# A change to a kernel

A Trainium2 kernel in Tile for eight cores. Each change is traced through the code before it is run; then its result is given, and at the end why.

## The inputs

From the reference program:

~~~python
D_MODEL = 1024
BATCH = 1
SEQ = 2048
DEPTH = 1
D_MIX = D_MODEL
GLA_WIDTH = D_MIX // 2
GLA_HEADS = 4
GLA_DK = GLA_WIDTH // 2 // GLA_HEADS
GLA_DV = GLA_WIDTH // GLA_HEADS
GLA_RANK = 16
GLA_TAU = 16.0
GLA_CHUNK = 64
DSA_WIDTH = D_MIX - GLA_WIDTH
DSA_HEADS = 8
DSA_DH = DSA_WIDTH // DSA_HEADS
DSA_PATTERN = ((128, 1), (512, 4), (2048, 16))
DSA_BLOCK = 128
REL_BUCKETS = 32
REL_MAX_DIST = 2048
D_FF = 4 * D_MODEL
EPS = 1e-6
NEG = -1e30
IN_SPLITS = (
    GLA_HEADS * GLA_DK,
    GLA_HEADS * GLA_DK,
    GLA_WIDTH,
    GLA_WIDTH,
    GLA_RANK,
    DSA_WIDTH,
    DSA_WIDTH,
    DSA_WIDTH,
)
D_IN = sum(IN_SPLITS)
kernel_name = "hymba_gla_dilated_swa_block"
_drawn_inputs = setup_float32
def setup_float32(seed: int = 0) -> dict:
    key = jax.random.key(0)
    ks = jax.random.split(key, 16)
    f32 = jnp.float32
    nrm = lambda k, shape, scale: jax.random.normal(k, shape, f32) * scale
    return {
        "x": jax.random.normal(ks[0], (BATCH, SEQ, D_MODEL), f32),
        "attn_norm_g": 1.0 + nrm(ks[1], (DEPTH, D_MODEL), 0.02),
        "w_in": nrm(ks[2], (DEPTH, D_MODEL, D_IN), D_MODEL ** -0.5),
        "gla_gate_w2": nrm(ks[3], (DEPTH, GLA_RANK, GLA_HEADS * GLA_DK), GLA_RANK ** -0.5),
        "gla_gate_b": nrm(ks[4], (DEPTH, GLA_HEADS * GLA_DK), 0.1),
        "gla_norm_g": 1.0 + nrm(ks[5], (DEPTH, GLA_WIDTH), 0.02),
        "rel_bias": nrm(ks[6], (REL_BUCKETS, DSA_HEADS), 0.1),
        "w_out": nrm(ks[7], (DEPTH, D_MIX, D_MODEL), D_MIX ** -0.5),
        "mlp_norm_g": 1.0 + nrm(ks[8], (DEPTH, D_MODEL), 0.02),
        "w_ff1": nrm(ks[9], (DEPTH, D_MODEL, D_FF), D_MODEL ** -0.5),
        "w_ff2": nrm(ks[10], (DEPTH, D_FF, D_MODEL), D_FF ** -0.5),
        "final_norm_g": 1.0 + nrm(ks[11], (D_MODEL,), 0.02),
    }
def setup_float32(seed=0):
    import zlib
    import numpy as np
    out = dict(_drawn_inputs(seed))
    spreads = {}
    factors = {'attn_norm_g': 2.97,
     'gla_gate_b': 3.05,
     'gla_norm_g': 6.558,
     'rel_bias': 6.869,
     'mlp_norm_g': 10.689,
     'final_norm_g': 7.989}
    for name, (base, spread) in spreads.items():
        noise = np.random.default_rng([zlib.crc32(name.encode()), seed]).standard_normal(out[name].shape)
        drawn = base * np.exp(spread * noise) if base else spread * noise
        out[name] = __import__('jax').numpy.asarray(drawn.astype(out[name].dtype))
    for name, factor in factors.items():
        out[name] = (out[name] * factor).astype(out[name].dtype)
    return out
def setup_inputs():
    return {k: jnp.asarray(v).astype(jnp.bfloat16) for k, v in setup_float32(0).items()}
~~~

## The kernel

This version passes the check below. Parts that the changes do not touch are left out, as marked.

~~~python
import math
import numpy as np
import ml_dtypes
import concourse.bass as bass
from concourse import mybir
BF = mybir.dt.bfloat16
F32 = mybir.dt.float32
ACT = mybir.ActivationFunctionType
ALU = mybir.AluOpType
AX = mybir.AxisListType
RG = [list(range(8))]
EPS = 1e-6
NEG = -1e30
DIL = (1, 4, 16)
def input_shard_spec():
    return {
        "x": (None, ("core_a", "core_b", "hbm"), None),
        "rel_bias": (None, ("core_a", "core_b", "hbm")),
    }
def _bucket(dist):
    max_exact = 16
    n = np.maximum(dist, 0)
    large = max_exact + (np.log(np.maximum(n, 1) / max_exact)
                         / math.log(2048 / max_exact) * (32 - max_exact)).astype(np.int32)
    large = np.minimum(large, 31)
    return np.where(n < max_exact, n, large).astype(np.int32)
def _consts():
    p = np.arange(128)
    cols = {}
    parts = []
    at = 0
    def add(name, a):
        nonlocal at
        a = np.asarray(a, np.float32)
        cols[name] = (at, at + a.shape[1])
        at += a.shape[1]
        parts.append(a)
# ... lines 38 to 48 left out
    add("z3", np.arange(144)[None, :] - 16 == 16 * (j % 8))
    add("z2", np.arange(132)[None, :] - 4 == 4 * (j % 32))
    add("m3", (j // 8) == np.arange(16)[None, :])
    add("m2", (j // 32) == np.arange(4)[None, :])
    return np.concatenate(parts, 1).astype(ml_dtypes.bfloat16), cols
def _onehot():
    vecs = []
    for d in DIL:
        x = np.arange(384)
        for s in (255 - x, x - 127):
            ok = (s >= 0) & (s <= 128)
            b = _bucket(np.where(ok, s, 0) * d)
            m = np.zeros((33, 384), np.float32)
            m[b, x] = ok
            m[32] = np.where(ok, 0.0, NEG)
            vecs.append(m)
    return np.concatenate(vecs, 1).astype(ml_dtypes.bfloat16)
def kernel(tc, ins, outs):
    nc = tc.nc
    out = outs[0]
    cnp, cc_ = _consts()
    cdram = nc.inline_tensor(cnp, name="kconst")
    ohdram = nc.inline_tensor(_onehot(), name="konehot")
    rk = np.zeros((8, 128, 8), np.float32)
    for r in range(8):
        rk[r] = (np.arange(8) < r)[None, :]
    rkdram = nc.inline_tensor(rk.astype(np.float32), name="krank")
    bdram = nc.dram_tensor("bias_vec", [6 * 384], BF)
    vdram = nc.dram_tensor("v_tok", [2048, 64], BF)
    from contextlib import ExitStack
    with ExitStack() as es:
        P = es.enter_context(tc.tile_pool(name="main", bufs=1))
        W = es.enter_context(tc.tile_pool(name="work", bufs=3))
        PS = es.enter_context(tc.tile_pool(name="ps", bufs=4, space=bass.MemoryType.PSUM))
        PO = es.enter_context(tc.tile_pool(name="po", bufs=1, space=bass.MemoryType.PSUM))
        RA = es.enter_context(tc.tile_pool(name="region", bufs=1))
# ... lines 85 to 87 left out
        def reg(r, shape, dt=BF, name=None, at=None):
            n = int(np.prod(shape[1:])) * sizes[dt]
            n = (n + 31) // 32 * 32
            if at is None:
                at = cur[r]
                cur[r] += n
            return RA.tile(shape, dt, name=name, offset=at)
        def slot(i):
            return A0 + 8192 * i if i < 6 else B0 + 8192 * (i - 6)
        def ps(dt=F32, shape=(128, 512)):
            return PS.tile(list(shape), dt, name="ps", tag="ps")
        pid = nc.sync.partition_id()
        xt = P.tile([128, 2, 1024], BF, name="xt")
        xv = ins["x"][0].rearrange("(t p) d -> p t d", p=128)
        for t in range(2):
            nc.sync.dma_start(out=xt[:, t, :], in_=xv[:, t, :])
        cb = P.tile([128, cnp.shape[1]], BF, name="cb")
        nc.sync.dma_start(out=cb[:], in_=cdram[:, :])
        def C(name):
            a, b = cc_[name]
            return cb[:, a:b]
        ident = C("id")
        gat = P.tile([128, 8], BF, name="gat")
        nc.scalar.dma_start(out=gat[:], in_=ins["attn_norm_g"][0].rearrange("(k p) -> p k", p=128),
                            allow_slow_non_contiguous=True)
        win = ins["w_in"][0].rearrange("(k p) c -> p k c", p=128)
        wqk = reg("A", [128, 8, 2, 512], BF, name="wqk")
        wv = reg("A", [128, 8, 512], BF, name="wv")
        wgqk = reg("A", [128, 8, 512], BF, name="wgqk")
        wgv = reg("A", [128, 8, 512], BF, name="wgv")
        wgr = reg("A", [128, 8, 512], BF, name="wgr")
        wgl = reg("A", [128, 8, 16], BF, name="wgl")
        for hh in range(2):
            for s in range(2):
                c0 = 1552 + 512 * s + 256 * hh
                nc.sync.dma_start(out=wqk[:, :, s, 256 * hh:256 * hh + 256], in_=win[:, :, c0:c0 + 256])
        nc.sync.dma_start(out=wv[:], in_=win[:, :, 2576:3088])
        nc.sync.dma_start(out=wgl[:], in_=win[:, :, 1536:1552])
        w2g = reg("B", [128, 256], BF, name="w2g")
        nc.vector.memset(w2g[:], 0.0)
        nc.scalar.dma_start(out=w2g[0:16, :], in_=ins["gla_gate_w2"][0])
        nc.scalar.dma_start(out=w2g[32:33, :], in_=ins["gla_gate_b"][0:1, :])
        nc.sync.dma_start(out=wgqk[:], in_=win[:, :, 0:512])
        nc.sync.dma_start(out=wgv[:], in_=win[:, :, 512:1024])
        nc.sync.dma_start(out=wgr[:], in_=win[:, :, 1024:1536])
        oh = reg("B", [64, 6 * 384], BF, name="oh", at=B0 + 57344)
        nc.vector.memset(oh[:], 0.0)
        nc.scalar.dma_start(out=oh[0:33, :], in_=ohdram[:, :])
        rel = P.tile([64, 1], BF, name="rel")
        nc.vector.memset(rel[:], 1.0)
        nc.scalar.dma_start(out=rel[0:32, :], in_=ins["rel_bias"][:, :], allow_slow_non_contiguous=True)
        bvec = reg("B", [1, 6 * 384], BF, name="bvec", at=B0 + 57344 + 4608)
        for b in range(6):
            pb = ps()
            nc.tensor.matmul(pb[0:1, 0:384], lhsT=rel[:], rhs=oh[:, 384 * b:384 * b + 384], start=True, stop=True)
            nc.vector.tensor_copy(bvec[:, 384 * b:384 * b + 384], pb[0:1, 0:384])
        nc.scalar.dma_start(out=bdram[:].rearrange("(o f) -> o f", o=1), in_=bvec[:])
        H = reg("B", [128, 6, 256], BF, name="H")
        hank = bass.AP(tensor=bdram, offset=0, ap=[[1, 128], [384, 6], [1, 256]])
        nc.scalar.dma_start(out=H[:], in_=hank)
        gg = P.tile([128, 4], BF, name="gg")
        nc.scalar.dma_start(out=gg[:], in_=ins["gla_norm_g"][0].rearrange("(k p) -> p k", p=128),
                            allow_slow_non_contiguous=True)
        gm = P.tile([128, 8], BF, name="gm")
        nc.scalar.dma_start(out=gm[:], in_=ins["mlp_norm_g"][0].rearrange("(k p) -> p k", p=128),
                            allow_slow_non_contiguous=True)
        gf = P.tile([128, 1024], BF, name="gf")
        nc.scalar.dma_start(out=gf[:], in_=ins["final_norm_g"][:].partition_broadcast(128))
        rmask = P.tile([128, 8], F32, name="rmask")
        nc.sync.dma_start(out=rmask[:], in_=rkdram[bass.ds(pid, 1), :, :].rearrange("a p r -> (a p) r"))
        epst = P.tile([128, 1], F32, name="epst")
        nc.vector.memset(epst[:], EPS)
        def rms(src, n, name):
            sq = W.tile([128, 1024], BF, name="sq", tag="sq", bufs=1)
            ss = W.tile([128, 1], F32, name="ss", tag="ss")
            nc.scalar.activation(sq[:, 0:n], src, ACT.Square, accum_out=ss[:])
            r = W.tile([128, 1], F32, name="rs", tag="rs")
            nc.scalar.activation(r[:], ss[:], ACT.Ln, scale=1.0 / n, bias=epst[:])
            nc.scalar.activation(r[:], r[:], ACT.Exp, scale=-0.5)
            return r
        nxT = reg("B", [128, 8, 256], BF, name="nxT")
        for t in range(2):
            r = rms(xt[:, t, :], 1024, "x")
            xn = W.tile([128, 1024], BF, name="xn", tag="xn", bufs=2)
            nc.vector.tensor_scalar(xn[:], xt[:, t, :], r[:], None, op0=ALU.mult)
            pt = ps(BF, (128, 8, 128))
            for k in range(8):
                nc.tensor.transpose(pt[:, k, :], xn[:, 128 * k:128 * k + 128], ident)
            nc.vector.tensor_tensor(out=nxT[:, :, 128 * t:128 * t + 128], in0=pt[:],
                                    in1=gat[:].unsqueeze(2).to_broadcast([128, 8, 128]), op=ALU.mult)
        qks = reg("B", [128, 8, 256], BF, name="qks")
        qk = reg("B", [128, 8, 256], BF, name="qk")
        for g in range(2):
            for s_ in range(2):
                pq = ps()
                for a in range(2):
                    j = 2 * g + a
# ... lines 185 to 187 left out
                for hh in range(2):
# ... lines 189 to 192 left out
                    else:
                        nc.vector.tensor_copy(dst, src)
        with tc.collective(replica_groups=RG, shared_outs=[qk[:]], sems=1) as cc:
            inc = cc.remote_dma_broadcast_einops(qk[:], qks[:], remote_sem=cc.sems[0],
                                                 rearrange="R p S f -> S p R f")
            cc.wait_inc(cc.sems[0], inc, acquire=[qk[:]])
        vs = reg("B", [128, 2, 512], BF, name="vs")
        for t in range(2):
            pv = ps()
            for k in range(8):
                nc.tensor.matmul(pv[:], lhsT=nxT[:, k, 128 * t:128 * t + 128], rhs=wv[:, k, :],
                                 start=(k == 0), stop=(k == 7))
            nc.vector.tensor_copy(vs[:, t, :], pv[:])
        vrecv = reg("B", [128, 8, 2, 64], BF, name="vrecv")
        with tc.collective(replica_groups=RG, shared_outs=[vrecv[:]], sems=1) as cc:
            inc = cc.remote_dma_broadcast_einops(vrecv[:], vs[:], remote_sem=cc.sems[0],
                                                 rearrange="R p t (S e) -> S p R t e")
            cc.wait_inc(cc.sems[0], inc, acquire=[vrecv[:]])
        nc.sync.dma_start(out=vdram[:, :].rearrange("(r t p) e -> p r t e", t=2, p=128), in_=vrecv[:])
        va = reg("B", [128, 3, 16, 128], BF, name="va")
        nc.gpsimd.memset(va[:, :, :, 64:128], 1.0)
        nc.gpsimd.tensor_copy(va[:, 0, :, 0:64], vrecv[:].rearrange("p r t e -> p (r t) e"))
        v2v = vdram[:, :].rearrange("(c i r) e -> i r c e", i=128, r=4)
        for rr in range(4):
            nc.sync.dma_start(out=va[:, 1, 4 * rr:4 * rr + 4, 0:64], in_=v2v[:, rr])
        nc.sync.dma_start(out=va[:, 2, :, 0:64], in_=vdram[:, :].rearrange("(i r) e -> i r e", r=16))
        pl = ps()
        for k in range(8):
            nc.tensor.matmul(pl[0:16, 0:256], lhsT=wgl[:, k, :], rhs=nxT[:, k, :], start=(k == 0), stop=(k == 7))
        glT = reg("B", [128, 256], BF, name="glT")
        nc.vector.memset(glT[:], 1.0)
        nc.vector.tensor_copy(glT[0:16, :], pl[0:16, 0:256])
        glog = reg("B", [128, 2, 256], BF, name="glog")
        pg = ps()
        for t in range(2):
            nc.tensor.matmul(pg[:, 256 * t:256 * t + 256], lhsT=glT[:, 128 * t:128 * t + 128], rhs=w2g[:],
                             start=True, stop=True)
        ga = W.tile([128, 512], F32, name="ga", tag="f512")
        nc.scalar.activation(ga[:], pg[:], ACT.Abs)
        nc.scalar.activation(ga[:], ga[:], ACT.Exp, scale=-1.0)
        nc.scalar.activation(ga[:], ga[:], ACT.Ln, bias=1.0)
        nc.vector.scalar_tensor_tensor(glog[:].rearrange("p t f -> p (t f)"), pg[:], 0.0, ga[:],
                                       op0=ALU.min, op1=ALU.subtract)
        gq = reg("B", [128, 2, 256], BF, name="gq")
        gk = reg("B", [128, 2, 256], BF, name="gk")
        gv = reg("B", [128, 2, 512], BF, name="gv")
        sg = reg("B", [128, 2, 512], BF, name="sg")
        for t in range(2):
            for nm, wt in (("qk", wgqk), ("v", wgv), ("r", wgr)):
                pj = ps()
                for k in range(8):
                    nc.tensor.matmul(pj[:], lhsT=nxT[:, k, 128 * t:128 * t + 128], rhs=wt[:, k, :],
                                     start=(k == 0), stop=(k == 7))
                if nm == "qk":
                    nc.vector.tensor_scalar(gq[:, t, :], pj[:, 0:256], 0.125, None, op0=ALU.mult)
                    nc.vector.tensor_copy(gk[:, t, :], pj[:, 256:512])
                elif nm == "v":
                    nc.scalar.copy(gv[:, t, :], pj[:])
                else:
                    e = W.tile([128, 512], F32, name="e", tag="f512")
                    nc.scalar.activation(e[:], pj[:], ACT.Exp, scale=-1.0)
                    nc.vector.tensor_scalar(e[:], e[:], 1.0, None, op0=ALU.add)
                    nc.vector.reciprocal(e[:], e[:])
                    nc.vector.tensor_tensor(out=sg[:, t, :], in0=pj[:], in1=e[:], op=ALU.mult)
        def cums(spec):
            pc = ps()
            for t in range(2):
                terms = spec[t]
                for n, (cn, src) in enumerate(terms):
                    nc.tensor.matmul(pc[:, 256 * t:256 * t + 256], lhsT=C(cn), rhs=glog[:, src, :],
                                     start=(n == 0), stop=(n == len(terms) - 1))
            return pc
        def expmul(pc, scale, src, name):
            e = W.tile([128, 512], F32, name="ex", tag="f512")
            nc.scalar.activation(e[:], pc[:], ACT.Exp, scale=scale)
            o = reg("B", [128, 2, 256], BF, name=name)
            nc.gpsimd.tensor_tensor(out=o[:].rearrange("p t f -> p (t f)"), in0=e[:],
                                    in1=src[:].rearrange("p t f -> p (t f)"), op=ALU.mult)
            return o
        pc = cums([[("rev", 0), ("ones16", 1)], [("rev", 1)]])
        keg = expmul(pc, 1.0, gk, "keg")
        pT = ps()
        for pr in range(2):
            for t in range(2):
# ... lines 277 to 283 left out
        nc.vector.tensor_copy(stv[64:128], pTv[64:128, :, 128:256])
        pD = ps()
        for t in range(2):
            for pr in range(2):
                c0 = pr * 4 + t * 2
                nc.tensor.matmul(pD[:, c0:c0 + 2], lhsT=glog[:, t, 128 * pr:128 * pr + 128], rhs=C("ch2"),
                                 start=True, stop=True)
        D = P.tile([128, 2, 4], F32, name="D")
        nc.scalar.activation(D[:].rearrange("p a c -> p (a c)"), pD[:, 0:8], ACT.Exp)
        Dt = P.tile([128, 2, 2], F32, name="Dt")
        nc.vector.tensor_tensor(out=Dt[:], in0=D[:, :, 0:2], in1=D[:, :, 2:4], op=ALU.mult)
        nc.vector.tensor_tensor(out=stsrc[:, 256:258].rearrange("p (a o) -> p a o", o=1), in0=Dt[:, :, 0:1], in1=Dt[:, :, 1:2],
                                op=ALU.mult)
        stall = reg("B", [128, 8, 264], BF, name="stall")
        with tc.collective(replica_groups=RG, shared_outs=[stall[:]], sems=1) as cc:
            inc = cc.remote_dma_broadcast_einops(stall[:], stsrc[:], remote_sem=cc.sems[0],
                                                 repeat="R p f -> S p R f")
            cc.wait_inc(cc.sems[0], inc, acquire=[stall[:]])
        kz0 = reg("B", [128, 2048], BF, name="kz0")
        kz1 = reg("B", [128, 2048], BF, name="kz1")
        nc.gpsimd.memset(kz0[64:128, :], 0.0)
        nc.gpsimd.memset(kz1[64:128, :], 0.0)
        nc.gpsimd.memset(kz1[64:65, :], 1.0)
        qkf = qk[:].rearrange("p r f -> p (r f)")
        nc.vector.tensor_copy(kz0[0:64, :], qkf[64:128, :])
        nc.scalar.copy(kz1[0:64, :], qkf[64:128, :])
        def tok(ap, b, blk, n=1):
            if b == 0:
                return ap[:, 128 * blk:128 * (blk + n)]
            if b == 1:
                r_, c_ = blk // 4, blk % 4
                v = ap.rearrange("p (i r) -> p r i", r=4)
                return v[:, r_, 128 * c_:128 * (c_ + n)]
            v = ap.rearrange("p (i r) -> p r i", r=16)
            return v[:, blk, 0:128]
        flip = C("flip")
        nm = P.tile([128, 48], BF, name="nm")
        def reduce_neg(outap, inap):
            nc.vector.tensor_reduce(out=outap, in_=inap, axis=AX.X, op=ALU.max, negate=True)
        def pass1_wide(b, blks):
            n = len(blks)
            pz = ps()
            nc.tensor.matmul(pz[:, 0:256 * n].rearrange("p (a f) -> p a f", a=n), lhsT=flip,
                             rhs=H[:, 2 * b, :].unsqueeze(1).to_broadcast([128, n, 256]),
                             start=True, stop=False, skip_group_check=True)
            for a, blk in enumerate(blks):
                nc.tensor.matmul(pz[:, 256 * a:256 * a + 256], lhsT=tok(qkf, b, blk), rhs=tok(kz0[:], b, blk - 1, 2),
                                 start=False, stop=(a == n - 1), skip_group_check=True)
            c0 = 16 * b + blks[0]
            st = (blks[1] - blks[0]) if n > 1 else 1
            reduce_neg(nm[:, c0:c0 + (n - 1) * st + 1:st], pz[:, 0:256 * n].rearrange("p (a f) -> p a f", a=n))
        def pass1_own(b, blks):
            n = len(blks)
            pz = ps()
            nc.tensor.matmul(pz[:, 0:128 * n].rearrange("p (a f) -> p a f", a=n), lhsT=flip,
                             rhs=H[:, 2 * b, 128:256].unsqueeze(1).to_broadcast([128, n, 128]),
                             start=True, stop=False, skip_group_check=True)
            for a, blk in enumerate(blks):
                nc.tensor.matmul(pz[:, 128 * a:128 * a + 128], lhsT=tok(qkf, b, blk), rhs=tok(kz0[:], b, blk, 1),
                                 start=False, stop=(a == n - 1), skip_group_check=True)
            c0 = 16 * b + blks[0]
            st = (blks[1] - blks[0]) if n > 1 else 1
            reduce_neg(nm[:, c0:c0 + (n - 1) * st + 1:st], pz[:, 0:128 * n].rearrange("p (a f) -> p a f", a=n))
# ... lines 347 to 357 left out
        ms2 = P.tile([128, 4, 4, 4], BF, name="ms2")
# ... lines 359 to 372 left out
        nM = P.tile([128, 16], BF, name="nM")
# ... lines 374 to 409 left out
        L = reg("B", [128, 3, 2, 256], BF, name="L")
# ... lines 411 to 428 left out
        Dm = P.tile([128, 8, 2], F32, name="Dm")
# ... lines 430 to 445 left out
        zero = P.tile([128, 128], BF, name="zero")
        nc.gpsimd.memset(zero[:], 0.0)
        ot = PO.tile([128, 2048], F32, name="ot", tag="po")
        for g in range(4):
            nc.tensor.matmul(ot[:, 512 * g:512 * g + 512], lhsT=zero[:], rhs=qkf[:, 0:512] if False else cb[:, 0:512],
                             start=True, stop=False, skip_group_check=True)
        def pv(b, blk, qblk, pt):
            if b == 2:
                v = ot[:].rearrange("p (i r) -> p r i", r=16)
                for g in range(4):
                    nc.tensor.matmul(v[:, qblk, 32 * g:32 * g + 32], lhsT=va[:, b, blk, :], rhs=pt[:, 32 * g:32 * g + 32],
                                     start=False, stop=False, skip_group_check=True)
            else:
                nc.tensor.matmul(tok(ot[:], b, qblk), lhsT=va[:, b, blk, :], rhs=pt, start=False, stop=False,
                                 skip_group_check=True)
        def pass2(b, items):
# ... lines 462 to 470 left out
            pt = W.tile([128, 512], BF, name="pt", tag="pt", bufs=4)
            nc.scalar.activation(pt[:, 0:w * n], pz[:, 0:w * n], ACT.Exp)
            for a, (blk, nq) in enumerate(items):
                if b == 0 and nq == 2 and blk % 4 != 3:
                    nc.tensor.matmul(ot[:, 128 * blk:128 * blk + 256], lhsT=va[:, b, blk, :], rhs=pt[:, w * a:w * a + 256],
                                     start=False, stop=False, skip_group_check=True)
                    continue
                for q_ in range(nq):
                    pv(b, blk, blk + q_, pt[:, w * a + 128 * q_:w * a + 128 * q_ + 128])
        for g in range(4):
            pass2(2, [(4 * g + a, 1) for a in range(4)])
# ... lines 482 to 491 left out
        for t in range(2):
            po = ps()
            first = True
            for h in range(4):
                nc.tensor.matmul(po[:, 128 * h:128 * h + 128], lhsT=atts[:, t, h, :], rhs=gv[:, t, 128 * h:128 * h + 128],
                                 start=first, stop=False, skip_group_check=True)
                first = False
            for pr in range(2):
                nc.tensor.matmul(po[:, 256 * pr:256 * pr + 256], lhsT=qgT[:, pr, 128 * t:128 * t + 128], rhs=Sb[:, pr, :],
                                 start=False, stop=False, skip_group_check=True)
            for cl in range(2):
                c = 2 * t + cl
                if c == 0:
                    continue
                for pr in range(2):
                    nc.tensor.matmul(po[64 * cl:64 * cl + 64, 256 * pr:256 * pr + 256],
                                     lhsT=qdT[:, pr, 64 * c:64 * c + 64], rhs=L[:, c - 1, pr, :],
                                     start=False, stop=True, skip_group_check=True)
            ssq = W.tile([128, 4], F32, name="ssq", tag="ssq")
            for h in range(4):
                junk = W.tile([128, 128], BF, name="junk", tag="junk")
                nc.scalar.activation(junk[:], po[:, 128 * h:128 * h + 128], ACT.Square, accum_out=ssq[:, h:h + 1])
            nc.scalar.activation(ssq[:], ssq[:], ACT.Ln, scale=1.0 / 128, bias=epst[:])
            nc.scalar.activation(ssq[:], ssq[:], ACT.Exp, scale=-0.5)
            for h in range(4):
                nc.vector.scalar_tensor_tensor(oa[:, t, 128 * h:128 * h + 128], po[:, 128 * h:128 * h + 128],
                                               ssq[:, h:h + 1], sg[:, t, 128 * h:128 * h + 128],
                                               op0=ALU.mult, op1=ALU.mult)
        oaT = reg("D", [128, 4, 256], BF, name="oaT")
        pt = ps(BF, (128, 4, 256))
        for t in range(2):
            for h in range(4):
                nc.tensor.transpose(pt[:, h, 128 * t:128 * t + 128], oa[:, t, 128 * h:128 * h + 128], ident)
        nc.vector.tensor_tensor(out=oaT[:], in0=pt[:], in1=gg[:].unsqueeze(2).to_broadcast([128, 4, 256]), op=ALU.mult)
        wo = P.tile([128, 8, 1024], BF, name="wo")
        wov = ins["w_out"][0].rearrange("(k p) d -> p k d", p=128)
        nc.sync.dma_start(out=wo[:, 0:4], in_=wov[:, 0:4])
        nc.sync.dma_start(out=wo[:, 4:8], in_=wov[:, 4:8])
        h1 = P.tile([128, 2, 1024], F32, name="h1")
        for t in range(2):
            for dh in range(2):
                pw = ps()
                for k in range(4):
                    nc.tensor.matmul(pw[:], lhsT=oaT[:, k, 128 * t:128 * t + 128], rhs=wo[:, k, 512 * dh:512 * dh + 512],
                                     start=(k == 0), stop=(k == 3))
                nc.vector.tensor_tensor(out=h1[:, t, 512 * dh:512 * dh + 512], in0=pw[:],
                                        in1=xt[:, t, 512 * dh:512 * dh + 512], op=ALU.add)
        ob = reg("D", [64, 8, 256], BF, name="ob")
        obf = ob[:].rearrange("p r f -> p (r f)")
        for g in range(4):
            rd = W.tile([64, 512], F32, name="rd", tag="rd", bufs=1)
            nc.vector.reciprocal(rd[:], ot[64:128, 512 * g:512 * g + 512])
            nc.vector.tensor_tensor(out=obf[:, 512 * g:512 * g + 512], in0=ot[0:64, 512 * g:512 * g + 512], in1=rd[:],
                                    op=ALU.mult)
        obr = reg("D", [64, 8, 256], BF, name="obr")
        with tc.collective(replica_groups=RG, shared_outs=[obr[:]], sems=1) as cc:
            inc = cc.remote_dma_broadcast_einops(obr[:], ob[:], remote_sem=cc.sems[0],
                                                 rearrange="R p S f -> S p R f")
            cc.wait_inc(cc.sems[0], inc, acquire=[obr[:]])
        obT = reg("D", [128, 4, 256], BF, name="obT")
        obrv = obr[:].rearrange("p (j two) f -> p two j f", two=2)
        nc.vector.tensor_copy(obT[0:64], obrv[:, 0])
        nc.gpsimd.tensor_copy(obT[64:128], obrv[:, 1])
        w1v = ins["w_ff1"][0].rearrange("(k p) f -> p k f", p=128)
        w2v = ins["w_ff2"][0].rearrange("(k p) f -> p k f", p=128)
        FW = W
        h2 = h1
        hT = P.tile([128, 8, 256], BF, name="hT")
        for t in range(2):
            for dh in range(2):
                pw = ps()
                for k in range(4):
                    nc.tensor.matmul(pw[:], lhsT=obT[:, k, 128 * t:128 * t + 128], rhs=wo[:, 4 + k, 512 * dh:512 * dh + 512],
                                     start=(k == 0), stop=(k == 3))
                nc.vector.tensor_tensor(out=h2[:, t, 512 * dh:512 * dh + 512], in0=pw[:],
                                        in1=h1[:, t, 512 * dh:512 * dh + 512], op=ALU.add)
            r = rms(h2[:, t, :], 1024, "h")
            hn = W.tile([128, 1024], BF, name="hn", tag="xn", bufs=2)
            nc.vector.tensor_scalar(hn[:], h2[:, t, :], r[:], None, op0=ALU.mult)
            pt = ps(BF, (128, 8, 128))
            for k in range(8):
                nc.tensor.transpose(pt[:, k, :], hn[:, 128 * k:128 * k + 128], ident)
            nc.vector.tensor_tensor(out=hT[:, :, 128 * t:128 * t + 128], in0=pt[:],
                                    in1=gm[:].unsqueeze(2).to_broadcast([128, 8, 128]), op=ALU.mult)
        print('regions', cur, 'end', {'A': B0, 'B': B0 + 76 * 1024, 'D': B0 + 92 * 1024})
        aT = reg("D", [128, 32, 256], BF, name="aT", at=B0 + 76 * 1024)
        for fb in range(8):
            w1t = reg("A", [128, 8, 512], BF, name="w1t", at=slot(fb))
            nc.sync.dma_start(out=w1t[:], in_=w1v[:, :, 512 * fb:512 * fb + 512])
            for f2 in range(2):
                pf = ps()
                for f1 in range(2):
                    fo = 256 * f2 + 128 * f1
                    for k in range(8):
                        nc.tensor.matmul(pf[:, 256 * f1:256 * f1 + 256], lhsT=w1t[:, k, fo:fo + 128], rhs=hT[:, k, :],
                                         start=(k == 0), stop=(k == 7))
                rl = W.tile([128, 512], BF, name="rl", tag="rl")
                nc.scalar.activation(rl[:], pf[:], ACT.Relu)
                a0 = 4 * fb + 2 * f2
                nc.vector.tensor_tensor(out=aT[:, a0:a0 + 2, :].rearrange("p a f -> p (a f)"), in0=rl[:], in1=rl[:],
                                        op=ALU.mult)
        y2 = PO.tile([128, 2, 1024], F32, name="y2", tag="po")
        w2t = []
        for kb in range(8):
            w2_ = reg("A", [128, 4, 1024], BF, name="w2t", at=slot(kb + 8 if kb < 6 else kb - 6))
            nc.sync.dma_start(out=w2_[:], in_=w2v[:, 4 * kb:4 * kb + 4])
            for kk in range(4):
                k = 4 * kb + kk
                for t in range(2):
                    for dh in range(2):
                        nc.tensor.matmul(y2[:, t, 512 * dh:512 * dh + 512], lhsT=aT[:, k, 128 * t:128 * t + 128],
                                         rhs=w2_[:, kk, 512 * dh:512 * dh + 512], start=(k == 0), stop=(k == 31))
        for t in range(2):
            nc.vector.tensor_tensor(out=h2[:, t, :], in0=y2[:, t, :], in1=h2[:, t, :], op=ALU.add)
            r = rms(h2[:, t, :], 1024, "o")
            yo = W.tile([128, 1024], BF, name="yo", tag="yo", bufs=2)
            nc.vector.scalar_tensor_tensor(yo[:], h2[:, t, :], r[:], gf[:], op0=ALU.mult, op1=ALU.mult)
            ya = reg("A", [128, 8, 1024], BF, name="ya", at=slot(2 + 2 * t))
            with tc.collective(replica_groups=RG, shared_outs=[ya[:]], sems=1) as cc:
                inc = cc.remote_dma_broadcast_einops(ya[:], yo[:], remote_sem=cc.sems[0], repeat="R p f -> S p R f")
                cc.wait_inc(cc.sems[0], inc, acquire=[ya[:]])
            nc.sync.dma_start(out=out[0].rearrange("(r t p) d -> t p r d", t=2, p=128)[t], in_=ya[:])
~~~

## The check

Each version is built for the chip and then run in the instruction-level simulator with its race detector on. The run must end, and the outputs must be finite and agree with the reference within bounds. A version can fail by a data race, a semaphore race, a deadlock, NaN or inf, wrong values, a read of memory that it has not written, or a refusal by the build. The simulator fills memory that was never written with NaN and refuses most reads of bytes that still belong to an earlier tile. Tile gives a tile its slot at its first write; tiles of one tag take their slots in the order in which the code first writes them, while other ready work may be reordered; a deadlock over slots is found when the kernel is built.

## Change 1, to the kernel above

~~~diff
--- before.py
+++ after.py
@@ -97,19 +97,32 @@
         def ps(dt=F32, shape=(128, 512)):
             return PS.tile(list(shape), dt, name="ps", tag="ps")
         pid = nc.sync.partition_id()
+        nc.scalar.preload_act_table_set("natural_log_exp_and_others")
+        def after(inst, dep):
+            tc.add_manual_dep(inst.ins, dep.ins.name, mybir.DependencyInfo(mybir.DependencyClass.Sync, mybir.DependencyReason.DATA),
+                              reason="keep the DMA queues short ahead of an exchange")
         xt = P.tile([128, 2, 1024], BF, name="xt")
         xv = ins["x"][0].rearrange("(t p) d -> p t d", p=128)
         for t in range(2):
             nc.sync.dma_start(out=xt[:, t, :], in_=xv[:, t, :])
         cb = P.tile([128, cnp.shape[1]], BF, name="cb")
-        nc.sync.dma_start(out=cb[:], in_=cdram[:, :])
+        nc.sync.dma_start(out=cb[:, 0:256], in_=cdram[:, 0:256])
         def C(name):
             a, b = cc_[name]
             return cb[:, a:b]
         ident = C("id")
-        gat = P.tile([128, 8], BF, name="gat")
-        nc.scalar.dma_start(out=gat[:], in_=ins["attn_norm_g"][0].rearrange("(k p) -> p k", p=128),
-                            allow_slow_non_contiguous=True)
+        gains = P.tile([32, 128], BF, name="gains")
+        nc.vector.memset(gains[:], 0.0)
+        nc.scalar.dma_start(out=gains[0:8, :], in_=ins["attn_norm_g"][0].rearrange("(k p) -> k p", p=128))
+        nc.scalar.dma_start(out=gains[8:16, :], in_=ins["mlp_norm_g"][0].rearrange("(k p) -> k p", p=128))
+        nc.scalar.dma_start(out=gains[16:20, :], in_=ins["gla_norm_g"][0].rearrange("(k p) -> k p", p=128))
+        gT = P.tile([128, 32], BF, name="gT")
+        pg_ = ps(BF, (128, 32))
+        nc.tensor.transpose(pg_[:], gains[:], ident[0:32, 0:32])
+        nc.vector.tensor_copy(gT[:], pg_[:])
+        gat, gm, gg = gT[:, 0:8], gT[:, 8:16], gT[:, 16:20]
+        gTf = P.tile([128, 32], F32, name="gTf")
+        nc.vector.tensor_copy(gTf[:], pg_[:])
         win = ins["w_in"][0].rearrange("(k p) c -> p k c", p=128)
         wqk = reg("A", [128, 8, 2, 512], BF, name="wqk")
         wv = reg("A", [128, 8, 512], BF, name="wv")
@@ -128,8 +141,7 @@
         nc.scalar.dma_start(out=w2g[0:16, :], in_=ins["gla_gate_w2"][0])
         nc.scalar.dma_start(out=w2g[32:33, :], in_=ins["gla_gate_b"][0:1, :])
         nc.sync.dma_start(out=wgqk[:], in_=win[:, :, 0:512])
-        nc.sync.dma_start(out=wgv[:], in_=win[:, :, 512:1024])
-        nc.sync.dma_start(out=wgr[:], in_=win[:, :, 1024:1536])
+        nc.sync.dma_start(out=cb[:, 256:], in_=cdram[:, 256:])
         oh = reg("B", [64, 6 * 384], BF, name="oh", at=B0 + 57344)
         nc.vector.memset(oh[:], 0.0)
         nc.scalar.dma_start(out=oh[0:33, :], in_=ohdram[:, :])
@@ -145,16 +157,6 @@
         H = reg("B", [128, 6, 256], BF, name="H")
         hank = bass.AP(tensor=bdram, offset=0, ap=[[1, 128], [384, 6], [1, 256]])
         nc.scalar.dma_start(out=H[:], in_=hank)
-        gg = P.tile([128, 4], BF, name="gg")
-        nc.scalar.dma_start(out=gg[:], in_=ins["gla_norm_g"][0].rearrange("(k p) -> p k", p=128),
-                            allow_slow_non_contiguous=True)
-        gm = P.tile([128, 8], BF, name="gm")
-        nc.scalar.dma_start(out=gm[:], in_=ins["mlp_norm_g"][0].rearrange("(k p) -> p k", p=128),
-                            allow_slow_non_contiguous=True)
-        gf = P.tile([128, 1024], BF, name="gf")
-        nc.scalar.dma_start(out=gf[:], in_=ins["final_norm_g"][:].partition_broadcast(128))
-        rmask = P.tile([128, 8], F32, name="rmask")
-        nc.sync.dma_start(out=rmask[:], in_=rkdram[bass.ds(pid, 1), :, :].rearrange("a p r -> (a p) r"))
         epst = P.tile([128, 1], F32, name="epst")
         nc.vector.memset(epst[:], EPS)
         def rms(src, n, name):
@@ -174,7 +176,7 @@
             for k in range(8):
                 nc.tensor.transpose(pt[:, k, :], xn[:, 128 * k:128 * k + 128], ident)
             nc.vector.tensor_tensor(out=nxT[:, :, 128 * t:128 * t + 128], in0=pt[:],
-                                    in1=gat[:].unsqueeze(2).to_broadcast([128, 8, 128]), op=ALU.mult)
+                                    in1=gat.unsqueeze(2).to_broadcast([128, 8, 128]), op=ALU.mult)
         qks = reg("B", [128, 8, 256], BF, name="qks")
         qk = reg("B", [128, 8, 256], BF, name="qk")
         for g in range(2):
@@ -196,6 +198,8 @@
             inc = cc.remote_dma_broadcast_einops(qk[:], qks[:], remote_sem=cc.sems[0],
                                                  rearrange="R p S f -> S p R f")
             cc.wait_inc(cc.sems[0], inc, acquire=[qk[:]])
+            trig = cc.last_trigger
+        after(nc.sync.dma_start(out=wgv[:], in_=win[:, :, 512:1024]), trig)
         vs = reg("B", [128, 2, 512], BF, name="vs")
         for t in range(2):
             pv = ps()
@@ -208,6 +212,8 @@
             inc = cc.remote_dma_broadcast_einops(vrecv[:], vs[:], remote_sem=cc.sems[0],
                                                  rearrange="R p t (S e) -> S p R t e")
             cc.wait_inc(cc.sems[0], inc, acquire=[vrecv[:]])
+            trig = cc.last_trigger
+        after(nc.sync.dma_start(out=wgr[:], in_=win[:, :, 1024:1536]), trig)
         nc.sync.dma_start(out=vdram[:, :].rearrange("(r t p) e -> p r t e", t=2, p=128), in_=vrecv[:])
         va = reg("B", [128, 3, 16, 128], BF, name="va")
         nc.gpsimd.memset(va[:, :, :, 64:128], 1.0)
@@ -216,6 +222,10 @@
         for rr in range(4):
             nc.sync.dma_start(out=va[:, 1, 4 * rr:4 * rr + 4, 0:64], in_=v2v[:, rr])
         nc.sync.dma_start(out=va[:, 2, :, 0:64], in_=vdram[:, :].rearrange("(i r) e -> i r e", r=16))
+        gf = P.tile([128, 1024], BF, name="gf")
+        nc.scalar.dma_start(out=gf[:], in_=ins["final_norm_g"][:].partition_broadcast(128))
+        rmask = P.tile([128, 8], F32, name="rmask")
+        nc.sync.dma_start(out=rmask[:], in_=rkdram[bass.ds(pid, 1), :, :].rearrange("a p r -> (a p) r"))
         pl = ps()
         for k in range(8):
             nc.tensor.matmul(pl[0:16, 0:256], lhsT=wgl[:, k, :], rhs=nxT[:, k, :], start=(k == 0), stop=(k == 7))
@@ -244,15 +254,14 @@
                     nc.tensor.matmul(pj[:], lhsT=nxT[:, k, 128 * t:128 * t + 128], rhs=wt[:, k, :],
                                      start=(k == 0), stop=(k == 7))
                 if nm == "qk":
-                    nc.vector.tensor_scalar(gq[:, t, :], pj[:, 0:256], 0.125, None, op0=ALU.mult)
-                    nc.vector.tensor_copy(gk[:, t, :], pj[:, 256:512])
+                    nc.scalar.mul(gq[:, t, :], pj[:, 0:256], 0.125)
+                    nc.scalar.copy(gk[:, t, :], pj[:, 256:512])
                 elif nm == "v":
                     nc.scalar.copy(gv[:, t, :], pj[:])
                 else:
                     e = W.tile([128, 512], F32, name="e", tag="f512")
                     nc.scalar.activation(e[:], pj[:], ACT.Exp, scale=-1.0)
-                    nc.vector.tensor_scalar(e[:], e[:], 1.0, None, op0=ALU.add)
-                    nc.vector.reciprocal(e[:], e[:])
+                    nc.gpsimd.tensor_scalar(e[:], e[:], 1.0, -1.0, op0=ALU.add, op1=ALU.pow)
                     nc.vector.tensor_tensor(out=sg[:, t, :], in0=pj[:], in1=e[:], op=ALU.mult)
         def cums(spec):
             pc = ps()
@@ -306,7 +315,7 @@
         nc.gpsimd.memset(kz1[64:65, :], 1.0)
         qkf = qk[:].rearrange("p r f -> p (r f)")
         nc.vector.tensor_copy(kz0[0:64, :], qkf[64:128, :])
-        nc.scalar.copy(kz1[0:64, :], qkf[64:128, :])
+        nc.vector.tensor_copy(kz1[0:64, :], qkf[64:128, :])
         def tok(ap, b, blk, n=1):
             if b == 0:
                 return ap[:, 128 * blk:128 * (blk + n)]
@@ -522,7 +531,7 @@
         for t in range(2):
             for h in range(4):
                 nc.tensor.transpose(pt[:, h, 128 * t:128 * t + 128], oa[:, t, 128 * h:128 * h + 128], ident)
-        nc.vector.tensor_tensor(out=oaT[:], in0=pt[:], in1=gg[:].unsqueeze(2).to_broadcast([128, 4, 256]), op=ALU.mult)
+        nc.vector.tensor_tensor(out=oaT[:], in0=pt[:], in1=gg.unsqueeze(2).to_broadcast([128, 4, 256]), op=ALU.mult)
         wo = P.tile([128, 8, 1024], BF, name="wo")
         wov = ins["w_out"][0].rearrange("(k p) d -> p k d", p=128)
         nc.sync.dma_start(out=wo[:, 0:4], in_=wov[:, 0:4])
@@ -540,7 +549,8 @@
         obf = ob[:].rearrange("p r f -> p (r f)")
         for g in range(4):
             rd = W.tile([64, 512], F32, name="rd", tag="rd", bufs=1)
-            nc.vector.reciprocal(rd[:], ot[64:128, 512 * g:512 * g + 512])
+            nc.scalar.activation(rd[:], ot[64:128, 512 * g:512 * g + 512], ACT.Ln)
+            nc.scalar.activation(rd[:], rd[:], ACT.Exp, scale=-1.0)
             nc.vector.tensor_tensor(out=obf[:, 512 * g:512 * g + 512], in0=ot[0:64, 512 * g:512 * g + 512], in1=rd[:],
                                     op=ALU.mult)
         obr = reg("D", [64, 8, 256], BF, name="obr")
@@ -548,6 +558,7 @@
             inc = cc.remote_dma_broadcast_einops(obr[:], ob[:], remote_sem=cc.sems[0],
                                                  rearrange="R p S f -> S p R f")
             cc.wait_inc(cc.sems[0], inc, acquire=[obr[:]])
+            trig = cc.last_trigger
         obT = reg("D", [128, 4, 256], BF, name="obT")
         obrv = obr[:].rearrange("p (j two) f -> p two j f", two=2)
         nc.vector.tensor_copy(obT[0:64], obrv[:, 0])
@@ -557,27 +568,34 @@
         FW = W
         h2 = h1
         hT = P.tile([128, 8, 256], BF, name="hT")
-        for t in range(2):
+        rt = P.tile([128, 2, 2], F32, name="rt")
+        for t in range(2):
+            hb = W.tile([128, 1024], BF, name="hb", tag="xn", bufs=2)
+            pws = []
             for dh in range(2):
                 pw = ps()
                 for k in range(4):
                     nc.tensor.matmul(pw[:], lhsT=obT[:, k, 128 * t:128 * t + 128], rhs=wo[:, 4 + k, 512 * dh:512 * dh + 512],
                                      start=(k == 0), stop=(k == 3))
-                nc.vector.tensor_tensor(out=h2[:, t, 512 * dh:512 * dh + 512], in0=pw[:],
-                                        in1=h1[:, t, 512 * dh:512 * dh + 512], op=ALU.add)
-            r = rms(h2[:, t, :], 1024, "h")
-            hn = W.tile([128, 1024], BF, name="hn", tag="xn", bufs=2)
-            nc.vector.tensor_scalar(hn[:], h2[:, t, :], r[:], None, op0=ALU.mult)
+                sl = slice(512 * dh, 512 * dh + 512)
+                nc.vector.tensor_tensor(out=hb[:, sl], in0=pw[:], in1=h1[:, t, sl], op=ALU.add)
+                nc.vector.tensor_tensor(out=h1[:, t, sl], in0=pw[:], in1=h1[:, t, sl], op=ALU.add)
             pt = ps(BF, (128, 8, 128))
             for k in range(8):
-                nc.tensor.transpose(pt[:, k, :], hn[:, 128 * k:128 * k + 128], ident)
-            nc.vector.tensor_tensor(out=hT[:, :, 128 * t:128 * t + 128], in0=pt[:],
-                                    in1=gm[:].unsqueeze(2).to_broadcast([128, 8, 128]), op=ALU.mult)
+                nc.tensor.transpose(pt[:, k, :], hb[:, 128 * k:128 * k + 128], ident)
+            nc.vector.tensor_tensor(out=hT[:, 0:4, 128 * t:128 * t + 128], in0=pt[:, 0:4],
+                                    in1=gm[:, 0:4].unsqueeze(2).to_broadcast([128, 4, 128]), op=ALU.mult)
+            for k in range(4, 8):
+                nc.scalar.mul(hT[:, k, 128 * t:128 * t + 128], pt[:, k, :], gTf[:, 8 + k:9 + k])
+            r = rms(h1[:, t, :], 1024, "h")
+            nc.vector.tensor_tensor(out=rt[:, t, 0:1], in0=r[:], in1=r[:], op=ALU.mult)
         print('regions', cur, 'end', {'A': B0, 'B': B0 + 76 * 1024, 'D': B0 + 92 * 1024})
         aT = reg("D", [128, 32, 256], BF, name="aT", at=B0 + 76 * 1024)
         for fb in range(8):
             w1t = reg("A", [128, 8, 512], BF, name="w1t", at=slot(fb))
-            nc.sync.dma_start(out=w1t[:], in_=w1v[:, :, 512 * fb:512 * fb + 512])
+            d = nc.sync.dma_start(out=w1t[:], in_=w1v[:, :, 512 * fb:512 * fb + 512])
+            if fb >= 6:
+                after(d, trig)
             for f2 in range(2):
                 pf = ps()
                 for f1 in range(2):
@@ -594,16 +612,26 @@
         w2t = []
         for kb in range(8):
             w2_ = reg("A", [128, 4, 1024], BF, name="w2t", at=slot(kb + 8 if kb < 6 else kb - 6))
-            nc.sync.dma_start(out=w2_[:], in_=w2v[:, 4 * kb:4 * kb + 4])
-            for kk in range(4):
-                k = 4 * kb + kk
-                for t in range(2):
-                    for dh in range(2):
-                        nc.tensor.matmul(y2[:, t, 512 * dh:512 * dh + 512], lhsT=aT[:, k, 128 * t:128 * t + 128],
-                                         rhs=w2_[:, kk, 512 * dh:512 * dh + 512], start=(k == 0), stop=(k == 31))
-        for t in range(2):
-            nc.vector.tensor_tensor(out=h2[:, t, :], in0=y2[:, t, :], in1=h2[:, t, :], op=ALU.add)
-            r = rms(h2[:, t, :], 1024, "o")
+            d = nc.sync.dma_start(out=w2_[:], in_=w2v[:, 4 * kb:4 * kb + 4])
+            if kb < 6:
+                after(d, trig)
+            w2t.append(w2_)
+        for t in range(2):
+            for dh in range(2):
+                sl = slice(512 * dh, 512 * dh + 512)
+                for k in range(32):
+                    nc.tensor.matmul(y2[:, t, sl], lhsT=aT[:, k, 128 * t:128 * t + 128], rhs=w2t[k // 4][:, k % 4, sl],
+                                     start=(k == 0), stop=(k == 31))
+                nc.vector.scalar_tensor_tensor(h2[:, t, sl], y2[:, t, sl], rt[:, t, 0:1], h2[:, t, sl], op0=ALU.mult, op1=ALU.add)
+            ss = W.tile([128, 2], F32, name="ss2", tag="ss2")
+            for dh in range(2):
+                sl = slice(512 * dh, 512 * dh + 512)
+                sq = W.tile([128, 1024], BF, name="sq", tag="sq", bufs=1)
+                nc.scalar.activation(sq[:, sl], h2[:, t, sl], ACT.Square, accum_out=ss[:, dh:dh + 1])
+            r = W.tile([128, 1], F32, name="rs", tag="rs")
+            nc.vector.tensor_tensor(out=r[:], in0=ss[:, 0:1], in1=ss[:, 1:2], op=ALU.add)
+            nc.scalar.activation(r[:], r[:], ACT.Ln, scale=1.0 / 1024, bias=epst[:])
+            nc.scalar.activation(r[:], r[:], ACT.Exp, scale=-0.5)
             yo = W.tile([128, 1024], BF, name="yo", tag="yo", bufs=2)
             nc.vector.scalar_tensor_tensor(yo[:], h2[:, t, :], r[:], gf[:], op0=ALU.mult, op1=ALU.mult)
             ya = reg("A", [128, 8, 1024], BF, name="ya", at=slot(2 + 2 * t))
~~~

### Trace

1. The diff, hunk by hunk.
- Start: an activation-table preload on ScalarE; helper `after`, adding a Sync dependency; `cb` loaded in two parts, columns 0:256 first; `gat`, `gg`, `gm` become slices of `gT`, a PE transpose of `gains` [32,128] through a `ps` slot; `gTf` is an F32 copy.
- `wgv`, `wgr` loads move behind the triggers of the first and second exchanges; `cb[:, 256:]` is loaded where they stood.
- `gf`, `rmask` loads move below the `va` loads; the old `gg`, `gm` loads go.
- `gq`, `gk` evacuation moves to ScalarE; the sigmoid denominator becomes one GpSimd add/pow; the `kz1` copy moves to VectorE.
- `rd` becomes Ln then Exp(-x) on ScalarE.
- The `w1t` loads for fb 6, 7 and `w2t` loads for kb 0..5 wait for the fourth exchange's trigger.
- The MLP norm moves after the MLP: `hT` holds unnormalised h·g, and `rt` = r² scales `y2`.
- FF2 loops are reordered; the final sum of squares is split by halves.

2. Does anything read `cb` before its part arrives? `ident = C("id")` is first used by `nc.tensor.transpose(pg_[:], gains[:], ident[0:32, 0:32])`. The position of "id" in `cb` is in the left-out lines of `_consts`. If "id" is outside 0:256, the `cb[:, 256:]` write comes later in program order and the transpose would read unwritten bytes. The cut at 256 suggests two leading 128-wide constants. The other printed uses (`rev`, `ones16`, `ch2`, `flip`) follow both loads in the code, except possible uses in lines 185 to 192, which also follow both. Only the place of "id" is unseen.

3. Gains: rows 0:8, 8:16, 16:20 are filled by DMA over a full memset, so rows 20:32 are zero. The transpose contracts 32 partitions and outputs [128,32] BF into PSUM. An identity corner of 32×32 fits. The output is 64 contiguous bytes of even element count, so the word-pair rule of the Trainium skill's PSUM page holds. Column k of `gT` is row k of `gains`: `gT[p,k]` = attn_norm_g[128k+p], matching the old `(k p) -> p k`. Columns 8:16 are the mlp gains and 16:20 the gla gains, matching the slices. Both copies read `pg_` before its slot is released.

`gat.unsqueeze(2)` acts on an AP, as the old `gat[:]` was. `gm[:, 0:4].unsqueeze(2)` is likewise an AP. Any other use of `gat[:]` would also be legal on an AP.

4. Pool size. Removed from `main`: `gat`, `gm`, `gg`. Added: `gains`, `gT`, `gTf`, `rt`; tens to hundreds of bytes each (256, 64, 128, 16). Tag `ss2` adds three small slots. Growth is below 1 KiB before padding, so the space sum is skipped.

5. `after(nc.sync.dma_start(out=wgv[:], ...), trig)`: `trig = cc.last_trigger` is read inside the `with`, after the broadcast and the wait. The DMA waits for an instruction earlier in program order. Could it block that trigger? The first exchange depends on `qks`, hence on `wqk`, `nxT`; none needs `wgv`, whose first reader is `pj` much later. Similarly `wgr` after the second trigger: `vs` depends on `wv` and `nxT`. There is no backward edge. The tiles `wgv` and `wgr` are taken with `reg` early but first written later.

Region "A" has fixed offsets; do later tiles overlap them before the write? `w1t` at `slot(fb)` overwrites the same bytes but is coded after all readers of `wg*`. Program order remains first write of `wgv`, its reads, then `w1t`.

6. Are the fourth-exchange dependencies acyclic? `trig` there is the trigger of the `obr` exchange, which needs `ob`, needing `ot` and `rd`. The `w1t` loads for fb 6, 7 and the `w2t` loads come after it in the code and wait for it. Does the trigger need anything they produce? `ob` is made from `qk`, `va` and pass outputs, all earlier. Placement: w1t for fb=6 is at `slot(6)` = B0, fb=7 at B0+8192. The `w2t` loads use slots 8..13 for kb 0..5, then 0 and 1 for kb 6, 7.

7. All eight `w2t` tiles now live at once. Do their ranges overlap? kb 0..5 give slots 8..13, that is B0+16384 through B0+65536. kb 6, 7 give A0 and A0+8192. Each tile is 4·1024·2 = 8192 bytes. These are distinct, and below aT at B0+76·1024 = B0+77824. kb 6, 7 reuse the bytes of `w1t` fb 0, 1, whose matmuls precede them in program order. The next reuse is `ya` at slot(2), slot(4): A0+16384 for t=0, 16384 bytes, and A0+32768 for t=1, reaching slot 5. `w2t` sits in 0, 1 and 8..13, so `ya` is clear of live `w2t`. This matters because at t=0 the exchange runs while t=1 matmuls still read every `w2t`; the ranges do not meet.

Remote writes into `ya` hit other cores' slots 2..5, which held `w1t` fb 2..5. The collective declares `shared_outs=[ya[:]]`, which was present before; a peer's early write needs the local readers finished, and the handshake is in that construct.

8. Does anything in B still live when the loads to slots 8..13 run? The Tile region overlap tracking orders a write on earlier tiles' accessors, including `kz0` and `kz1`, and all of these are earlier in the code. Region D starts at B0+76 KiB; `aT` at that address takes 16 KiB and ends at B0+92 KiB, unchanged.

9. Operand legality. `nc.scalar.mul(gq[:, t, :], pj[:, 0:256], 0.125)` reads PSUM and writes SBUF on ScalarE: legal. `nc.gpsimd.tensor_scalar(e[:], e[:], 1.0, -1.0, op0=ALU.add, op1=ALU.pow)` has SBUF only, so the no-PSUM rule is kept. e = exp(-r), 1+e ≥ 1, pow -1 is the reciprocal; finite unless exp overflows, and r here is order 3 times a few sigma. The Trainium skill does not say whether pow is accepted there. `nc.scalar.mul(hT[:, k, ...], pt[:, k, :], gTf[:, 8 + k:9 + k])` uses an F32 [128,1] scale: the ScalarE page allows a per-partition scale operand. For k=4..7 columns 12..15, the gm gains 4..7: correct.

10. `rd`: `nc.scalar.activation(rd[:], ot[64:128, ...], ACT.Ln)` moves partitions 64:128 to 0:64, as the reciprocal did. `ot[64:128]` is the softmax denominator from the ones in `va`. Is it positive and within Ln's range? With nM subtracting a maximum over all branches (partly left out), the sum is at least about one term exp(0), up to a few hundred or thousands. With ln error of a few ulps and exp 165 ulp, the relative error is near 1e-5. No bank conflict: Tile serialises same-bank pairs of engines, and `ot` matmuls come first.

11. Preloading `natural_log_exp_and_others`: Square, Abs, Relu, Copy are fillers by the ScalarE page's account; the back end inserts loads before any function needing another set. A preload adds a load.

12. Is the moved norm algebraically right? Old: hn = h·r, FF1 input hn·gm, relu², FF2, add. r > 0 scales each token, so relu(r·u)² = r²·relu(u)², and FF2 is linear. So y = r²·y2_raw, which `scalar_tensor_tensor(h2, y2, rt[:, t, 0:1], h2, mult, add)` forms. `rt[:, t, 0:1]` = r·r with token on partitions; y2 also has tokens on partitions. Matches. One PSUM input, the others in SBUF.

Magnitudes: gm is about 10.7; bf16 covers the raw FF1 output and its square with the same relative error. Rounding h to bf16 (`hb`) precedes normalising: same relative size as before.

`hb` computes pw+h1 before h1 is overwritten: the write to `hb` reads old `h1`, then `h1` is updated in program order. Not doubled. `pws` is unused.

13. PSUM pools. `pt` inside the loop takes one `ps` slot after two `pw` are evacuated; four slots of a bank each, plus the 4-bank `po`, total 8. `y2` reuses `po` after `ot`'s last read in `rd`/`ob`; the matmul groups are now 32 consecutive k per bank, start at k=0, each (t,dh) in its own 2 KiB bank. VectorE reading bank 0 while PE writes bank 1 is no conflict.

14. Final norm: `ss[:, 0:1]` + `ss[:, 1:2]` is the full square sum; both columns are written by accum_out before. `sq[:, sl]` is a partial write with no reader. scale 1/1024, eps: as `rms`. `h2` is `h1`, complete after both dh.

15. Tags and slots: `hb` shares tag "xn" with bufs=2: two `xn`, then two `hb`, each released by its transposes before reuse. `r` in the loop, tag "rs" bufs=3, is read at once. In the last part `sq` bufs=1 rotates through each dh on ScalarE; no reader holds it.

16. `gf` and `rmask` moved: first use of `rmask` is in the left-out lines 411 to 445 or near, all after `pl`; `gf` is used last. `kz1` on VectorE writes rows 0:64 while the GpSimd memsets fill 64:128, then 64:65.

17. Weighing: no printed line leads to a failure. The riskiest accesses are the early transpose through `ident`, closed only if "id" lies in columns 0:256 of the unseen `_consts`, and the eight live `w2t` tiles beside `ya`, closed by `at=slot(kb + 8 if kb < 6 else kb - 6)` against `slot(2 + 2 * t)`. A smaller doubt is the GpSimd pow. The forecast is a pass.

Verdict before the run: it passes the check (chance of passing: 79 in 100).

### Result

The version was refused by the build.

~~~text
AssertionError: tensor_scalar on nc.gpsimd: op0=add and op1=pow must each be one of bypass, add, subtract, mult, max, min, is_equal, is_gt, is_ge, is_le, is_lt, the Pool engine's TENSOR_SCALAR op set (neuron-cc: NCC_IXCG966 "Instruction engine check failed (Pool)"; a bit-vector op pair is a Vector-engine-only form there, NCC_IBIR766). not_equal and the bit-vector ops run on nc.vector.tensor_scalar; divide, pow, mod and abs_max on neither engine's tensor_scalar
~~~

## Trying a fix

The message names one call: a `tensor_scalar` on `nc.gpsimd` with `op0=add` and `op1=pow`. The only such line printed is `nc.gpsimd.tensor_scalar(e[:], e[:], 1.0, -1.0, op0=ALU.add, op1=ALU.pow)` in the `else` arm of the `pj` loop, which change 1 put in place of a VectorE add and reciprocal. `add` is in the Pool list, `pow` is not, and the message rules `pow` out on VectorE's `tensor_scalar` too, so moving the call cannot help. Step 9 left this open. A repair has to give 1/(1+e) in `e` before the `sg` product. ScalarE can form it as exp(-ln(1+e)), with the forms already used for `ga` and `rd`. That keeps VectorE relieved; restoring `nc.vector.reciprocal` would not. No other printed line uses `ALU.pow`.

~~~diff
--- before.py
+++ after.py
@@ -262,5 +262,6 @@
                     e = W.tile([128, 512], F32, name="e", tag="f512")
                     nc.scalar.activation(e[:], pj[:], ACT.Exp, scale=-1.0)
-                    nc.gpsimd.tensor_scalar(e[:], e[:], 1.0, -1.0, op0=ALU.add, op1=ALU.pow)
+                    nc.scalar.activation(e[:], e[:], ACT.Ln, bias=1.0)
+                    nc.scalar.activation(e[:], e[:], ACT.Exp, scale=-1.0)
                     nc.vector.tensor_tensor(out=sg[:, t, :], in0=pj[:], in1=e[:], op=ALU.mult)
         def cums(spec):
~~~

Both new lines copy accepted forms: `bias=1.0` with Ln on `ga`, and Exp with `scale=-1.0`. The argument 1+e is at least 1, so Ln is finite and not negative and the result lies in (0, 1]. No tile, slot or space is added, and both functions are in the preloaded set. Table error stays far below bf16 rounding. The remaining risk is a fault in the later hunks, such as the exchange dependencies, that the build had not reached. Chance of passing: 83 in 100.

The patched version passed the check.

The run confirms that the build accepts the Ln and Exp pair and that the outputs agree with the reference; the patched version was not run on a chip. The patch cures the fault for the check. It gives up GpSimd's share of the gate: two more ScalarE passes over `e` replace its one. An add of 1.0 on GpSimd followed by `nc.vector.reciprocal` was another repair, but would have returned half of that work to VectorE.

## Why change 1 failed

Shape, dtype and memory do not enter. Before the change the reciprocal was VectorE's own instruction, `nc.vector.reciprocal(e[:], e[:])`, and the `tensor_scalar` in front of it carried a plain add, so no power op was asked of any engine.

On a chip. The build refuses this version, so no program exists and nothing reaches a chip.

The trace in hindsight. Step 9 went wrong. It reached the right line, checked memory and values ("e = exp(-r), 1+e ≥ 1, pow -1 is the reciprocal"), left acceptance of the op open and moved on; step 17 called it "a smaller doubt" and forecast a pass. Acceptance was assumed without support. Among the printed lines this is the only pow, the only two-op `tensor_scalar` and the only `tensor_scalar` given to GpSimd, so nothing printed of the kernel before the change vouches for it.

Step 17 ranked an unseen place first: the position of "id" in `cb`. The patched version keeps the 0:256 split and passes, so that doubt was no fault. Step 12's "One PSUM input, the others in SBUF" holds by recount: `y2` is in PSUM, `rt` and `h2` in SBUF.

One smaller slip had no part in the refusal. Step 11 credits the ScalarE page with Square as a filler of every table set, while the page's list of fillers reads relu, copy, identity and abs.

To carry over. When elementwise work moves to GpSimd's `tensor_scalar`, check each of `op0` and `op1` against that engine's op set as the message gives it; pow is in neither engine's `tensor_scalar`, and an op with no precedent in the passing kernel counts as an open risk of refusal.
